# A change to a kernel

A Trainium2 kernel in raw Bass. Each change is traced through the code before it is run; then its result is given, and at the end why.

## The inputs

From the reference program:

~~~python
D_MODEL = 1024
BATCH = 1
SEQ = 1024
DEPTH = 2
GRID_W = 64
Q_BLOCK = 128
HEAD_DIM = 64
EPS = 1e-6
ROPE_THETA = 10000.0
A_HEADS = 8
A_KV_HEADS = 2
A_GROUPS = A_HEADS // A_KV_HEADS
A_Q = A_HEADS * HEAD_DIM
A_KV = A_KV_HEADS * HEAD_DIM
A_OUT = A_Q
B_HEADS = 8
B_NOPE = 64
B_ROPE = 32
B_V = 64
B_Q_LORA = 256
B_KV_LORA = 128
B_OUT = B_HEADS * B_V
C_HEADS = 16
C_KV_HEADS = 4
C_GROUPS = C_HEADS // C_KV_HEADS
C_Q = C_HEADS * HEAD_DIM
C_KV = C_KV_HEADS * HEAD_DIM
WINDOW = 128
EVEN_IN = A_Q + 2 * A_KV + A_OUT + B_Q_LORA + B_KV_LORA + B_ROPE + B_OUT
EVEN_MIX = A_OUT + B_OUT
ODD_IN = C_Q + 2 * C_KV + C_Q
ODD_MIX = C_Q
N_EVEN = (DEPTH + 1) // 2
N_ODD = DEPTH // 2
DEPTH_2 = 1
CHUNK = 64
D_MIX = D_MODEL
D_LRU = D_MIX // 2
LRU_BLOCKS = 8
LRU_BLOCK = D_LRU // LRU_BLOCKS
CONV_WIDTH = 4
LRU_C = 8.0
GLA_HEADS = 4
GLA_DV = (D_MIX - D_LRU) // GLA_HEADS
GLA_DK = GLA_DV // 2
GLA_K = GLA_HEADS * GLA_DK
GLA_V = GLA_HEADS * GLA_DV
GATE_RANK = 16
GATE_TAU = 16.0
def setup_inputs(seed=0):
    out = dict(first_inputs(seed))
    for name, value in second_inputs(seed + 1).items():
        if name != "x":
            out[name + "_2"] = value
    return out
def setup_inputs(seed=0):
    import zlib
    import numpy as np
    out = dict(_drawn_inputs(seed))
    spreads = {}
    factors = {'norm_w': 8.0,
     'a_q_norm': 8.0,
     'a_k_norm': 8.0,
     'b_q_lora_norm': 8.0,
     'b_kv_lora_norm': 8.0,
     'c_sink': 8.0,
     'norm1_2': 2.899,
     'lru_ba_2': 36.326,
     'lru_bi_2': 32.542,
     'gla_b_alpha_2': 8.0,
     'gla_norm_2': 6.818,
     'norm2_2': 4.29,
     'final_norm_2': 7.767,
     'conv_b_2': 3.217}
    for name, (base, spread) in spreads.items():
        noise = np.random.default_rng([zlib.crc32(name.encode()), seed]).standard_normal(out[name].shape)
        drawn = base * np.exp(spread * noise) if base else spread * noise
        out[name] = __import__('jax').numpy.asarray(drawn.astype(out[name].dtype))
    for name, factor in factors.items():
        out[name] = (out[name] * factor).astype(out[name].dtype)
    return out
~~~

## The kernel

This version passes the check below. Parts that the changes do not touch are left out, as marked.

~~~python
from contextlib import ExitStack
import numpy as np
import concourse.bass as bass
from concourse import mybir
F32 = mybir.dt.float32
F32R = mybir.dt.float32r
ALU = mybir.AluOpType
ACT = mybir.ActivationFunctionType
AX_X = mybir.AxisListType.X
P = 128
SEQ = 1024
DM = 1024
TT = SEQ // P
DT = DM // P
HALF = 512
HD = 64
# ... lines 17 to 22 left out
C_HEADS, C_KV = 16, 4
# ... lines 24 to 29 left out
WIN = 3 * P
E_Q, E_K, E_V, E_GA, E_CQ, E_CKV, E_KR, E_GB = 0, 512, 640, 768, 1280, 1536, 1664, 1696
O_Q, O_K, O_V, O_G = 0, 1024, 1280, 1536
S_LX, S_LG, S_Q, S_K, S_V, S_G, S_Z = 0, 512, 1024, 1280, 1536, 2048, 2560
def shape_constants():
# ... lines 35 to 47 left out
    at = angles(tok, B_ROPE)
    ang_b = np.tile(np.concatenate([at, at]), (4, 1))
    rel = np.arange(WIN)[None, :] - P - np.arange(P)[:, None]
    away = np.where(np.abs(rel) <= P, -np.abs(rel), -1e30).astype(f)
    slopes = (2.0 ** (-8.0 * np.arange(1, C_HEADS + 1, dtype=f) / C_HEADS)).astype(f)
    slopes = np.tile(slopes[None, :], (P, 1))
# ... lines 54 to 56 left out
    at, where = 0, {}
# ... lines 58 to 61 left out
class Signal:
    def __init__(self, sem, known):
        self.sem, self.known, self.n, self.values = sem, known, 0, {}
    def up(self, *key, by=1):
        self.n += by
        self.values[key] = self.n
        return self.sem, by
    def landed(self, *key):
        return self.up(*key, by=16)
    def at(self, *key):
        return self.sem, (1 if self.known is None else self.known[key])
    def all_so_far(self):
        return self.sem, self.n
    def steps(self, *names):
        return [Step(self, name) for name in names]
# ... lines 77 to 79 left out
    def up(self, *key):
        return self.chain.up(self.name, *key)
    def at(self, *key):
        return self.chain.at(self.name, *key)
def rows(i, n=P):
    return slice(i * n, (i + 1) * n)
def halves(h):
    return slice(h * HALF, (h + 1) * HALF)
def build(nc, d, where, known):
    pe, act, dve, pool, sp = nc.tensor, nc.scalar, nc.vector, nc.gpsimd, nc.sync
    ctx = ExitStack()
    signals = {}
    def signal(name):
        signals[name] = Signal(ctx.enter_context(nc.semaphore(name)), known[name] if known else None)
        return signals[name]
    BASE = 16512
    def place(name, kb, shape, dt=F32):
        return nc.alloc_sbuf_tensor_at(name, shape, dt, offset=BASE + int(kb * 1024))
    def const(name):
        a, n = where[name]
        return d["consts"][:, a:a + n]
    ps = ctx.enter_context(nc.psum_tensor("ps", [P, 8, HALF], F32))
    def pair(b, r=slice(0, P)):
        return ps[r, b:b + 2, :].rearrange("p b n -> p (b n)")
    MOD = place("MOD", 0, [P, 48])
    COLA = place("COLA", 0.25, [P, P])
    COLB = place("COLB", 0.75, [P, 48])
    GS = place("GS", 1.0, [P, 2, DT])
# ... lines 108 to 118 left out
    IDENT = place("IDENT", 2.0625, [P, P])
    SM = place("SM", 2.5625, [P, 2, 3, TT])
    SLOPE = place("SLOPE", 2.75, [P, C_HEADS])
    SINK = place("SINK", 2.8125, [P, C_HEADS])
    NSINK = place("NSINK", 2.875, [P, C_HEADS])
    X = place("X", 3, [P, DT, SEQ])
    SQX = place("SQX", 35, [P, 3, SEQ])
    MIX = place("MIX", 79.5, [P, DT, SEQ])
    T1 = place("T1", 111.5, [P, 2, SEQ])
# ... lines 128 to 130 left out
    HH = place("HH", 143.5, [P, DT, SEQ], F32R)
    HL = place("HL", 175.5, [P, DT, SEQ], F32R)
# ... lines 133 to 135 left out
    FIRST = Stage(X, SQX, HH, HL)
# ... lines 137 to 142 left out
    def tile(*args, **more):
        tiles.append(Tile(*args, **more))
        return len(tiles) - 1
    def cols(w, c0, m=P):
        v = w.rearrange("(k p) n -> p k n", p=P)
        return lambda dst: [(dst, v[:, :, c0:c0 + m])]
# ... lines 149 to 156 left out
    w_high, w_low, w_used = signal("w_high"), signal("w_low"), signal("w_used")
    ev_act, ev_dve = signal("ev_act"), signal("ev_dve")
    def evicted(t):
        return (ev_act if tiles[t].gone == "act" else ev_dve).at(t)
    def sp_weights(t):
        if t >= 2:
            sp.wait_ge(*w_low.at(t - 2))
        raw, _, _ = places(t)
        for dst, src in tiles[t].pieces(raw):
            sp.dma_start(dst, src).then_inc(*w_loaded[t % 2].landed(t))
    def act_high(t):
        raw, high, _ = places(t)
        user = t - 2
        while user >= 0 and tiles[user].own:
            user -= 2
        act.wait_ge(*w_loaded[t % 2].at(t))
        if user >= 0:
            act.wait_ge(*w_used.at(user))
        act.activation(high[:, :, :], raw[:, :, :], ACT.Copy).then_inc(*w_high.up(t))
    def pool_low(t):
        raw, high, low = places(t)
        pool.wait_ge(*w_high.at(t))
        pool.tensor_tensor(low[:, :, :], raw[:, :, :], high[:, :, :].bitcast(F32), ALU.subtract).then_inc(*w_low.up(t))
    def pe_feature(t, k, high, low):
        s, w = t % 2, tiles[t]
        _, wh, wl = places(t)
# ... lines 183 to 194 left out
    def pe_tile(t, high, low, made=None, beside=None):
        for k in range(tiles[t].kt):
            if made:
                pe.wait_ge(*made(k))
            pe_feature(t, k, high, low)
            if beside:
                beside(k)
    def pe_two_tiles(first, second, high, low, made):
        for k in range(DT - 2):
            pe.wait_ge(*made(k))
            pe_feature(first, k, high, low)
            pe_feature(second, k, high, low)
        for t in (first, second):
            for k in range(DT - 2, DT):
                pe.wait_ge(*made(k))
                pe_feature(t, k, high, low)
    def act_evict(t, dst, func=ACT.Copy, scale=1.0):
        act.wait_ge(*w_used.at(t))
        act.activation(dst, pair(2 * (t % 2), slice(0, tiles[t].out)), func, scale=scale).then_inc(*ev_act.up(t))
    even_in, odd_in, second_in = d["even_w_in"][0], d["odd_w_in"][0], d["w_in_2"][0]
# ... lines 215 to 222 left out
    def nope(i):
        def pieces(dst):
            v = dst.rearrange("p k (h e) -> p k h e", h=2)
            return [(v[:, k, :, :], uq[:, k, 2 * i:2 * i + 2, 0:B_NOPE]) for k in range(2)]
        return pieces
    def ropes(i):
        def pieces(dst):
            v = dst.rearrange("p k (h e) -> p k h e", h=4)
            return [(v[:, k, :, :], uq[:, k, 4 * i:4 * i + 4, B_NOPE:]) for k in range(2)]
        return pieces
    B_PARTS = [("n", 0), ("k", 0), ("r", 0), ("r", 1), ("n", 1), ("k", 1), ("n", 2), ("k", 2), ("n", 3), ("k", 3)]
    uk = d["b_w_uk"][0].rearrange("c h e -> c (h e)")
    B_PROJ = [tile(cols(uk, i * P), kt=1) if part == "k" else tile((nope if part == "n" else ropes)(i), kt=2)
              for part, i in B_PARTS]
    EVEN_FIRST, ODD_FIRST = own_places("EVEN_FIRST", 111.5, 115.5, 63), own_places("ODD_FIRST", 35, 39, 47)
# ... lines 238 to 245 stand in the diff
    S_KEY = [tile(cols(second_in, S_K + i * P)) for i in range(2)]
    S_VAL = [tile(cols(second_in, S_V + i * P)) for i in range(4)]
    S_QRY = [tile(cols(second_in, S_Q + i * P)) for i in range(2)]
    S_GATES = [tile(cols(second_in, c0 + i * P)) for c0 in (S_LG, S_G) for i in range(4)]
    S_OUT = [tile(cols(d["w_out_2"][0], i * P), gone="dve") for i in range(8)]
    def act_two_tiles(first):
        act_high(first)
        act_high(first + 1)
# ... lines 254 to 256 left out
    def act_square(n, f, buffer=None, gain=1.0, made=sq_made, summed=sq_summed, at=FIRST):
# ... lines 258 to 260 left out
        act.activation(buffer[:, f % 2, :], at.x[:, f, :], ACT.Square, scale=gain).then_inc(*made.up(n, f))
    def act_last_square(n, h, buffer=None, gain=1.0, made=sq_made, summed=sq_summed, at=FIRST):
        buffer, f = buffer or at.sq, DT - 1
        act.wait_ge(*summed.at(n, f - 2))
        act.activation(buffer[:, f % 2, halves(h)], at.x[:, f, halves(h)], ACT.Square, scale=gain).then_inc(*made.up(n, f, h))
    def dve_add_last_square(n, h, buffer=SQX, made=sq_made, summed=sq_summed):
# ... lines 267 to 269 left out
        dve.tensor_tensor(buffer[:, 2, halves(h)], buffer[:, 2, halves(h)], buffer[:, f % 2, halves(h)], ALU.add).then_inc(
# ... lines 271 to 278 left out
        for _ in range(n):
            pe.matmul(ps[:, bank, 0:P], IDENT[:, :], IDENT[:, :], start=True, stop=True)
    def pe_token_sums(n, bank, buffer=SQX, summed=sq_summed, by_halves=True):
# ... lines 282 to 295 left out
    def dve_spread(n, rc, at=FIRST, spot=None):
        spot = at.sq[:, 0, :] if spot is None else spot
        dve.wait_ge(*rc_made.at(n))
        for h in range(2):
            dve.tensor_copy(spot[:, halves(h)].rearrange("p (t n) -> p t n", t=4),
                            rc[:, 4 * h:4 * h + 4].unsqueeze(2).to_broadcast([P, 4, P])).then_inc(*spread_made.up(n, h))
    def pe_spread(n, at=FIRST, spot=None, bank=6):
        spot = at.sq[:, 0, :] if spot is None else spot
        for t in range(TT):
            if t % 4 == 0:
                pe.wait_ge(*spread_made.at(n, t // 4))
# ... lines 307 to 318 stand in the diff
                p = f - 1
# ... lines 320 to 332 stand in the diff
            act.activation(HH[:, f, :], mix(f), ACT.Copy).then_inc(*m_high.up(n, f))
    def dve_split_mix(n, mix):
        for f in range(DT):
            dve.wait_ge(*m_high.at(n, f))
            dve.tensor_tensor(HL[:, f, :], mix(f), HH[:, f, :].bitcast(F32), ALU.subtract).then_inc(*m_low.up(n, f))
    def dve_last_residual(t, gate=None, at=FIRST):
        f = DT - 1
        dve.wait_ge(*w_used.at(t))
        for h in range(2):
            dve.scalar_tensor_tensor(at.x[:, f, halves(h)], ps[:, 2 * (t % 2) + h, :], gate[:, f:f + 1] if gate is not None else 1.0,
                                     at.x[:, f, halves(h)], ALU.mult, ALU.add).then_inc(*(ev_dve.up(t) if h else ev_dve.up(t, 0)))
    def dve_residual(t, f, gate=None, at=FIRST):
        dve.wait_ge(*w_used.at(t))
        dve.scalar_tensor_tensor(at.x[:, f, :], pair(2 * (t % 2)), gate[:, f:f + 1] if gate is not None else 1.0, at.x[:, f, :],
                                 ALU.mult, ALU.add).then_inc(*ev_dve.up(t))
    def act_out_tiles(ts, n, more=None, at=FIRST):
# ... lines 349 to 377 left out
        for name, src, n in of:
# ... lines 379 to 393 left out
    x_turned, x_copied, x_spilled, x_back = signal("x_turned"), signal("x_copied"), signal("x_spilled"), signal("x_back")
# ... lines 395 to 439 left out
        for i, (dst, src) in enumerate(packs):
# ... lines 441 to 541 left out
    def act_modulate():
        act.wait_ge(*mod_made.at(0, "gain"))
        for f in range(DT):
            if f % 2 == 0:
# ... lines 546 to 548 left out
                act.activation(T1[:, 0, :], XN[:, f, :], ACT.Identity, bias=MOD[:, f:f + 1],
                               scale=GS[:, 0, f:f + 1]).then_inc(*act_scaled.up(f))
# ... lines 551 to 563 left out
    CQH, CQL = place("CQH", 35, [P, 2, SEQ], F32R), place("CQL", 15, [P, 2, SEQ], F32R)
    CKH, CKL = place("CKH", 23, [P, 1, SEQ], F32R), place("CKL", 27, [P, 1, SEQ], F32R)
# ... lines 566 to 582 left out
    def sp_swap(r, src, dst, parts, width=16):
# ... lines 584 to 615 left out
    def act_rope_copy(t, r, gain, rows_=slice(0, P), square=True, G=None):
# ... lines 617 to 643 left out
    def dve_rope_add(r, dst, cos, sin, rows_=slice(0, P)):
# ... lines 645 to 664 left out
    def pe_even_proj():
        def beside(j, k):
# ... lines 667 to 773 left out
        for j, (hi, lo, gain) in enumerate(((CQH[:, 0, :], CQL[:, 0, :], col["q_lora"][:, 0:1]),
                                            (CQH[:, 1, :], CQL[:, 1, :], col["q_lora"][:, 1:2]),
                                            (CKH[:, 0, :], CKL[:, 0, :], col["kv_lora"][:, 0:1]))):
# ... lines 777 to 858 left out
    QN, KN, QR = place("QN", 143.5, [P, 4, SEQ]), place("KN", 159.5, [P, 4, SEQ]), place("QR", 175.5, [P, 2, SEQ])
# ... lines 860 to 880 left out
    def act_query(D, h, piece):
# ... lines 882 to 888 left out
        else:
            src, at = QR[rows(h % 4, 32), h // 4, :], rope_parts_of(h)[piece - 3]
# ... lines 891 to 896 left out
    def rest_query(eng, D, h, piece):
# ... lines 898 to 907 left out
        else:
            src, parts = QR[rows(h % 4, 32), h // 4, :], rope_parts_of(h)
# ... lines 910 to 1006 left out
    def act_dense(D, beside=None):
# ... lines 1008 to 1043 left out
    def pool_dense(D, beside=None):
# ... lines 1045 to 1095 left out
    def act_attention_a():
        def beside(s):
# ... lines 1098 to 1108 left out
    def pool_attention_a():
        pool.wait_ge(*va_copied.at())
        pool.wait_ge(*w_used.at(EVEN_PROJ[-1]))
        def beside(s):
# ... lines 1113 to 1145 left out
    def pe_b_proj():
        pe.wait_ge(*e_done.at("A", N - 1))
        pe.wait_ge(*uv_low.at())
        for i, t in enumerate(B_PROJ):
            high, low = (CKH, CKL) if B_PARTS[i][0] == "k" else (CQH, CQL)
# ... lines 1151 to 1185 left out
    def dve_b_proj():
        for r in range(2):
            g, dst = BG[:, (r + 1) % 2, :], QR[:, r, :]
# ... lines 1189 to 1198 left out
    def act_attention_b():
        def beside(s):
# ... lines 1201 to 1208 left out
    def pool_attention_b():
        pool.wait_ge(*vb_copied.at(TT - 1))
        pool.wait_ge(*w_used.at(B_PROJ[-1]))
        def beside(s):
# ... lines 1213 to 1240 left out
    def pool_even_out():
        pool_in_turn()
        for t in EVEN_OUT[1:]:
            pool_low(t)
    def dve_even_out():
# ... lines 1246 to 1249 left out
        for f, t in enumerate(EVEN_OUT[:-1]):
            dve_residual(t, f, MOD[:, 16:24])
            dve_add_square(1, f)
        dve_last_residual(EVEN_OUT[-1], MOD[:, 16:24])
# ... lines 1254 to 1257 left out
        dve_spread(1, RC)
    QC, KC = place("QC", 3, [P, DT, SEQ]), place("KC", 35, [P, 2, SEQ])
# ... lines 1260 to 1334 stand in the diff
        dve.wait_ge(*soft.at("two"))
        dve.reciprocal(SP8[:, 3, :], SP8[:, 2, :]).then_inc(*soft.up("over"))
        dve.wait_ge(*soft.at("over"))
        dve.tensor_tensor(SP8[:, 4, :], SP8[:, 1, :], SP8[:, 3, :], ALU.mult).then_inc(*soft.up("z"))
        dve.wait_ge(*soft.at("z"))
        dve.tensor_tensor(SP8[:, 5, :], SP8[:, 4, :], SP8[:, 4, :], ALU.mult).then_inc(*soft.up("zz"))
        dve.memset(SP8[:, 6, :], 1.0 / (2 * terms + 1)).then_inc(*soft.up("sum", terms))
        dve.wait_ge(*soft.at("zz"))
        for k in range(terms - 1, -1, -1):
            dve.wait_ge(*soft.at("sum", k + 1))
            dve.tensor_tensor(SP8[:, 6, :], SP8[:, 6, :], SP8[:, 5, :], ALU.mult).then_inc(*soft.up("times", k))
            dve.wait_ge(*soft.at("times", k))
            dve.tensor_scalar(SP8[:, 6, :], SP8[:, 6, :], 1.0 / (2 * k + 1), None, ALU.add).then_inc(*soft.up("sum", k))
        dve.wait_ge(*soft.at("sum", 0))
        dve.tensor_tensor(SP8[:, 6, :], SP8[:, 6, :], SP8[:, 4, :], ALU.mult).then_inc(*soft.up("atanh"))
        dve.tensor_scalar(SP8[:, 7, :], lam, -1.0, 0.0, ALU.mult, ALU.max).then_inc(*soft.up("max"))
        dve.wait_ge(*soft.at("max"))
        dve.scalar_tensor_tensor(SP8[:, 7, :], SP8[:, 6, :], 2.0, SP8[:, 7, :], ALU.mult, ALU.add).then_inc(*soft.up("plus"))
# ... lines 1353 to 1361 stand in the diff
            dve.wait_ge(*c_key_high.at(0, r))
            dve.tensor_tensor(C_KL[0][rows(r, HD), :], KC[0:HD, 0, :], C_KH[0:HD, 0, :].bitcast(F32),
                              ALU.subtract).then_inc(*c_key_low0.up(0, r))
        for t in range(2):
            dve.wait_ge(*c_query_high.at(t))
            dve.tensor_tensor(C_QL[:, t, :], QC[:, t, :], C_QH[t][:, :].bitcast(F32), ALU.subtract).then_inc(
                *c_query_low0.up(t))
    NG = C_KV * TT
    NU = 2 * NG
    C_KH, C_QL = place("C_KH", 59, [P, C_KV, SEQ], F32R), place("C_QL", 3, [P, DT, SEQ], F32R)
    C_KL = [place(f"C_KL{i}", kb, [P, SEQ], F32R) for i, kb in enumerate((107.5, 149.75, 153.75, 157.75))]
    C_QH = [place(f"C_QH{i}", kb, [P, SEQ], F32R) for i, kb in enumerate((51, 55, 161.75, 165.75))]
    C_VS = place("C_VS", 169.75, [P, 2, TT, P], F32R)
    C_PTH, C_PTL = place("C_PTH", 177.75, [P, 2, 3, 4, P], F32R), place("C_PTL", 189.75, [P, 2, 3, 4, P], F32R)
    C_SB, C_PR = place("C_SB", 143.5, [P, 4, WIN + 1]), place("C_PR", 133.5, [P, 4, WIN + 1])
    C_OT, C_O2 = place("C_OT", 139.53125, [P, HALF]), [place("C_O20", 141.53125, [P, 2 * P]), place("C_O21", 117.75, [P, 2 * P])]
    AWAY, C_RID, C_G = place("AWAY", 75, [P, WIN]), place("C_RID", 76.5, [P, 2 * P]), place("C_G", 77.5, [P, 2, 2 * P])
    BF = [place("BF0", 111.5, [P, 4, WIN]), place("BF1", 127.5, [P, 4, WIN])]
    C_RS, C_RI, C_NM = (place(n, 117.5 + 0.03125 * i, [P, 2, 4]) for i, n in enumerate(("C_RS", "C_RI", "C_NM")))
    c_tables = signal("c_tables")
# ... lines 1382 to 1384 left out
    c_raised, c_high, c_moved, c_key_high, c_query_high, c_sink = signal("c_act").steps(
        "raised", "high", "moved", "key_high", "query_high", "sink")
    c_pool = signal("c_pool")
    c_mixed, c_wide, c_bias, c_v_high, c_values, c_key_low, c_query_low = c_pool.steps(
# ... lines 1389 to 1398 left out
    def pe_c_scores(u):
        g, p = u // 2, u % 2
        i, n = g // TT, g % TT
        lo, hi, _ = window(n)
# ... lines 1403 to 1407 left out
        high, low = C_QH[t % 4], C_QL[:, t, :]
# ... lines 1409 to 1416 left out
    def pe_c_turn(u):
        p = u % 2
        lo, hi, _ = window(u // 2 % TT)
# ... lines 1420 to 1427 left out
    def pe_c_spread(g):
# ... lines 1429 to 1431 left out
        for t in range(2):
            last = pe.transpose(ps[:, 7, rows(t)], C_RID[:, rows(t)], IDENT[:, :])
        last.then_inc(*c_spread.up(g))
    def pe_c_values(g):
        i, n = g // TT, g % TT
        lo, hi, _ = window(n)
# ... lines 1438 to 1442 left out
        for k in range(hi - lo):
            for m, pt in enumerate((C_PTH, C_PTL)):
                last = pe.matmul(ps[:, 6, :], C_VS[:, i % 2, lo + k, :], pt[:, g % 2, k, :, :].rearrange("p h n -> p (h n)"),
# ... lines 1446 to 1458 stand in the diff
                pe_c_spread((u - 3) // 2)
            if u % 2 == 0 and 4 <= u:
                pe_c_values((u - 4) // 2)
    def dve_c_bias(u, j):
        g, hd = u // 2, 2 * (u % 2) + j
# ... lines 1464 to 1469 left out
        if n == 0:
            dve.wait_ge(*c_bias.at(i, hd))
# ... lines 1472 to 1474 left out
    def of_pair(u, pt):
        lo, hi, _ = window(u // 2 % TT)
# ... lines 1477 to 1479 left out
    def dve_c_low(u):
        low, turned = of_pair(u, C_PTL)
        high, _ = of_pair(u, C_PTH)
        dve.wait_ge(*c_high.at(u))
        dve.tensor_tensor(low, turned, high.bitcast(F32), ALU.subtract).then_inc(*c_low.up(u))
# ... lines 1485 to 1487 left out
            dve.wait_ge(*c_wide.at(g - 2))
        dve.reciprocal(C_RI[:, g % 2, :], C_RS[:, g % 2, :]).then_inc(*c_inverse.up(g))
# ... lines 1490 to 1495 stand in the diff
                          ps[:, 7, 0:2 * P].rearrange("p (t n) -> p t n", t=2), mix_pair(i, n),
                          ALU.mult).then_inc(*c_gated.up(g))
    def dve_c_add(g):
# ... lines 1499 to 1501 left out
        for e in range(2):
            high, low = (x.rearrange("p (t e n) -> p e t n", t=2, e=2)[:, e]
                         for x in (ps[0:HD, 6, :], C_OT[0:HD, :]))
            last = dve.tensor_tensor(C_O2[g % 2][rows(e, HD), :].rearrange("p (t n) -> p t n", t=2), high, low, ALU.add)
        last.then_inc(*c_added.up(g))
    def dve_attention_c():
        dve.wait_ge(*c_sinks.at())
        for u in range(NU + 6):
# ... lines 1510 to 1517 left out
                dve_c_gate((u - 4) // 2)
            if u % 2 == 1 and 5 <= u < NU + 5:
# ... lines 1520 to 1532 stand in the diff
        if i:
            act.wait_ge(*c_raised.at(16 * i - 1, 1))
        act.activation(C_SB[:, :, WIN:WIN + 1], NSINK[:, 4 * i:4 * i + 4].unsqueeze(2), ACT.Copy).then_inc(*c_sink.up(i))
    def act_c_raise(u, j):
        g, hd = u // 2, 2 * (u % 2) + j
        lo, hi, _ = window(g % TT)
        c0 = WIN - (hi - lo) * P
# ... lines 1540 to 1542 left out
        act.activation(C_PR[:, hd, c0:WIN + 1], C_SB[:, hd, c0:WIN + 1], ACT.Exp, bias=C_NM[:, g % 2, hd:hd + 1], scale=-1.0,
                       accum_out=C_RS[:, g % 2, hd:hd + 1]).then_inc(*c_raised.up(u, j))
    def act_c_high(u):
        high, turned = of_pair(u, C_PTH)
        act.wait_ge(*c_turned.at(u))
        if u >= 4:
            act.wait_ge(*c_summed.at(u // 2 - 2))
        act.activation(high, turned, ACT.Copy).then_inc(*c_high.up(u))
    def act_c_move(g):
# ... lines 1552 to 1558 stand in the diff
                act.wait_ge(*c_sink.at(u // 16))
            if u < NU:
# ... lines 1561 to 1567 left out
            if i < C_KV:
                if u % 16 == 5:
                    act_c_keys(i)
                elif u % 16 in (7, 9):
                    act_c_query(2 * i + (u % 16 - 7) // 2)
# ... lines 1573 to 1583 left out
    def pool_c_bias(i, hd):
        if i >= 2:
            pool.wait_ge(*c_biased.at(16 * (i - 1) - 1, 1))
        c_pool_in_turn()
        pool.tensor_scalar(BF[i % 2][:, hd, :], AWAY[:, :], SLOPE[:, 4 * i + hd:4 * i + hd + 1], None, ALU.mult).then_inc(
            *c_bias.up(i, hd))
    def pool_c_keys(i):
        base = (i % 2) * HD
        for r in range(2):
            pool.wait_ge(*c_key_high.at(i, 1))
            c_pool_in_turn()
            pool.tensor_tensor(C_KL[i][rows(r, HD), :], KC[base:base + HD, i // 2, :],
                               C_KH[base:base + HD, i, :].bitcast(F32), ALU.subtract).then_inc(*c_key_low.up(i, r))
    def pool_c_query(t):
        pool.wait_ge(*c_query_high.at(t))
        c_pool_in_turn()
        pool.tensor_tensor(C_QL[:, t, :], QC[:, t, :], C_QH[t % 4][:, :].bitcast(F32), ALU.subtract).then_inc(
            *c_query_low.up(t))
    def pool_c_wide(g):
# ... lines 1603 to 1606 left out
        pool.tensor_copy(C_RID[:, :].rearrange("p (h n) -> p h n", h=4),
                         C_RI[:, g % 2, :].unsqueeze(2).to_broadcast([P, 4, HD])).then_inc(*c_wide.up(g))
    def pool_c_mix(g):
        i, n = g // TT, g % TT
        mix = mix_pair(i, n)
        pool.wait_ge(*c_added.at(g))
        c_pool_in_turn()
# ... lines 1614 to 1620 stand in the diff
            if u % 2 == 0 and 2 <= u <= NU:
                pool_c_wide((u - 2) // 2)
# ... lines 1623 to 1625 left out
            if i < C_KV:
                if u % 16 in (1, 2, 3, 4):
                    pool_c_bias(i, u % 16 - 1)
# ... lines 1629 to 1634 left out
            elif u % 16 == 6 and u < NU:
                c_pool_in_turn()
                pool_low(ODD_OUT[0])
                pool.wait_ge(*w_low.at(ODD_OUT[0]))
# ... lines 1639 to 1642 left out
    def sp_odd_out():
        sp.wait_ge(*c_values.at(C_KV - 1))
# ... lines 1645 to 1664 left out
    def act_odd_out():
        act.wait_ge(*c_mixed.at(NG - 1))
        act_split_mix(1, mix_of)
        def gained(f, h=None):
            gain = col["final_norm"][:, f:f + 1]
# ... lines 1670 to 1820 left out
    def pe_second_proj():
        def beside(j, k):
# ... lines 1823 to 2036 left out
        dve_normalize(2, GAINS, None, turned="gained")
# ... lines 2038 to 2094 left out
        act_out_tiles(S_OUT, 3, more, at=LAST)
# ... lines 2096 to 2111 left out
        dve_last_residual(t, at=LAST)
# ... lines 2113 to 2117 left out
    NPAIR, NPROD, RING, HK, NPLAIN = D_FF // P, 7, 6, DT // 2, 2
# ... lines 2119 to 2122 left out
    WSR = place("WSR", 95, [P, RING, HK, P])
# ... lines 2124 to 2198 left out
        src = WSR[:, q % RING, :, :] if is_sum(j, o) else w_block(*plain_block(j, o))
# ... lines 2200 to 2334 left out
        for i, dst in enumerate({M3: (CG[:, N2], CU[:, N2]), M5: (CG[:, N1],), M2: (CU[:, N1],)}[o]):
# ... lines 2336 to 2428 left out
    def dve_add(j, name, after, dst, a, b, op=ALU.add, copied=None, waits=()):
# ... lines 2430 to 2435 left out
    def dve_after(j, o):
        bank = [ps[:, b, :] for b in range(4)]
# ... lines 2438 to 2637 left out
_INS = ["x", "c", "norm_w", "ada_w", "ada_b", "even_w_in", "a_q_norm", "a_k_norm", "b_q_lora_norm", "b_kv_lora_norm",
        "b_w_uq", "b_w_uk", "b_w_uv", "even_w_out", "odd_w_in", "c_sink", "odd_w_out", "final_norm", "norm1_2",
# ... lines 2640 to 2642 left out
def kernel(**inputs):
# ... lines 2644 to 2648 left out
    def program(known):
        nc = bacc.Bacc("TRN2", target_bir_lowering=False, num_devices=1)
# ... lines 2651 to 2656 stand in the diff
    r = run_bass_kernel_spmd(nc, [{f"in_{name}": a for name, a in arrays.items()}], core_ids=[0])
    return r.results[0]["out_x"]
~~~

## The check

Each version is built for the chip and then run in the instruction-level simulator with its race detector on. The run must end, and the outputs must be finite and agree with the reference within bounds. A version can fail by a data race, a semaphore race, a deadlock, NaN or inf, wrong values, a read of memory that it has not written, or a refusal by the build. The simulator fills memory that was never written with NaN and refuses most reads of bytes that still belong to an earlier tile. The race detector takes semaphore waits and drains, with what follows from them, as order. Queue order serves between TensorE's matmuls and transposes, except in the row-tile case below; on another engine it does not order a compute instruction's write after an earlier compute instruction's read, whatever the distance. It also counts as data races, when nothing orders them, two engines on one PSUM bank and 32-partition quadrant, reads included; two matmuls from different row tiles of one tiling mode into one bank and quadrant; and two Pool instructions in which different Q7 cores both read or both write the same 16 partitions, the cores being counted from each operand's start partition. A wait on an engine's compute instruction covers its earlier compute instructions. Most reads of SBUF or PSUM bytes last written under another tensor's name are refused, padding included.

## Change 1, to the kernel above

~~~diff
--- before.py
+++ after.py
@@ -238,8 +238,6 @@
     EVEN_OUT = [tile(cols(d["even_w_out"][0], i * P), gone="dve", own=None if i else EVEN_FIRST) for i in range(8)]
     KEYS_FIRST, LRU_FIRST = own_places("KEYS_FIRST", 59, 63, 67), own_places("LRU_FIRST", 67.25, 71.25, 75.25)
     ODD_KV = [tile(cols(odd_in, O_K + i * P), own=None if i else KEYS_FIRST) for i in range(4)]
-    ODD_Q = [tile(cols(odd_in, O_Q + i * P)) for i in range(8)]
-    ODD_GATES = [tile(cols(odd_in, O_G + i * P)) for i in range(8)]
     ODD_OUT = [tile(cols(d["odd_w_out"][0], i * P), gone="dve", own=None if i else ODD_FIRST) for i in range(8)]
     S_LRU = [tile(cols(second_in, S_LX + i * P), own=None if i else LRU_FIRST) for i in range(4)]
     S_Z16 = tile(cols(second_in, S_Z, 16), m=16, stacked=True)
@@ -307,12 +305,14 @@
             last = pe.transpose(pair(bank)[:, rows(t)], spot[:, rows(t)], IDENT[:, :])
         last.then_inc(*spread_turned.up(n))
     n_scaled, n_high, n_low = signal("n_scaled"), signal("n_high"), signal("n_low")
-    def dve_normalize(n, gain, shift, turned=None, at=FIRST):
+    def dve_normalize(n, gain, shift, turned=None, at=FIRST, plain=None):
         dve.wait_ge(*spread_turned.at(turned or n))
         for f in range(DT + 1):
             if f < DT:
                 if f >= 2:
                     dve.wait_ge(*n_low.at(n, f - 2))
+                    if plain:
+                        dve.wait_ge(*plain.at(f - 2))
                 dve.scalar_tensor_tensor(T1[:, f % 2, :], at.x[:, f, :], gain[:, f:f + 1], pair(6), ALU.mult,
                                          ALU.mult).then_inc(*n_scaled.up(n, f))
             if f:
@@ -320,13 +320,15 @@
                 dve.wait_ge(*n_high.at(n, p))
                 dve.scalar_tensor_tensor(at.low[:, p, :], T1[:, p % 2, :], shift[:, p:p + 1] if shift is not None else 0.0,
                                          at.high[:, p, :].bitcast(F32), ALU.add, ALU.subtract).then_inc(*n_low.up(n, p))
-    def act_normalize(n, shift, beside={}, at=FIRST):
+    def act_normalize(n, shift, beside={}, at=FIRST, plain=None):
         for f in range(DT):
             if f in beside:
                 beside[f]()
             act.wait_ge(*n_scaled.at(n, f))
             act.activation(at.high[:, f, :], T1[:, f % 2, :], ACT.Identity,
                            bias=shift[:, f:f + 1] if shift is not None else 0.0).then_inc(*n_high.up(n, f))
+            if plain:
+                plain(f)
     m_high, m_low = signal("m_high"), signal("m_low")
     def act_split_mix(n, mix):
         for f in range(DT):
@@ -1260,75 +1262,274 @@
     VC, VFC = place("VC", 43, [P, TT, C_KV * HD]), place("VFC", 51, [P, 2, SEQ])
     vc_turned, vc_copied = signal("vc_turned"), signal("vc_copied")
     soft = signal("soft")
-    ODD_PROJ = ODD_KV + ODD_Q + ODD_GATES
     GATE67 = place("GATE67", 103.5, [P, 26, SEQ])
     def mix_of(f):
         return GATE67[:, 25 * (f - 6), :] if f >= 6 else MIX[:, f, :]
     def mix_pair(i, n):
         return GATE67[:, 0:26:25, rows(n)] if i == C_KV - 1 else MIX[:, 2 * i:2 * i + 2, rows(n)]
+    NB, ORING, K1, K2, T_1, T_2 = 8, 4, slice(0, DT // 2), slice(DT // 2, DT), halves(0), halves(1)
+    ONE, TWO, THREE, FOUR, FIVE, SIX, SEVEN = range(1, 8)
+    O_ORDER = [(THREE, FIVE, TWO, SIX, FOUR, SEVEN, ONE)] * (NB - 1) + [(SEVEN, ONE, THREE, FIVE, TWO, SIX, FOUR)]
+    O_STEPS = [(j, o) for j in range(NB) for o in O_ORDER[j]]
+    O_SUMS = {FIVE: ((0, 0), (0, 1), ALU.add), TWO: ((1, 0), (1, 1), ALU.add), ONE: ((0, 0), (1, 1), ALU.add),
+              SEVEN: ((0, 1), (1, 1), ALU.subtract), SIX: ((1, 0), (0, 0), ALU.subtract)}
+    O_PLAIN = {THREE: (0, 0), FOUR: (1, 1)}
+    O_SHARES = {ONE: ((0, 0, 1), (1, 1, 1)), TWO: ((1, 0, 1), (1, 1, -1)), THREE: ((0, 1, 1), (1, 1, 1)),
+                FOUR: ((0, 0, 1), (1, 0, 1)), FIVE: ((0, 1, 1), (0, 0, -1)), SIX: ((1, 1, 1),), SEVEN: ((0, 0, 1),)}
+    EARLY, LATE = ODD_KV[2] % 2, ODD_KV[3] % 2
+    O_RAW = place("O_RAW", 79.5, [P, DT, SEQ])
+    O_HIGH = place("O_HIGH", 79.5, [P, DT, SEQ], F32R)
+    O_S3, O_S3R = place("O_S3", 59, [P, 2, DT // 2, HALF], F32R), place("O_S3R", 67, [P, DT // 2, HALF])
+    O_W = [[place("O_W00", 111.5, [P, DT, P]), place("O_W01", 115.5, [P, DT, P])],
+           [place("O_W10", 127.5 + 4 * LATE, [P, DT, P]), place("O_W11", 135.5 + 4 * LATE, [P, DT, P])]]
+    O_SLOT = (119.5, 123.5, 127.5 + 4 * EARLY, 135.5 + 4 * EARLY)
+    O_WH = [place(f"O_WH{i}", kb, [P, DT // 2, P], F32R) for i, kb in enumerate(O_SLOT)]
+    O_WL = [place(f"O_WL{i}", kb + 2, [P, DT // 2, P], F32R) for i, kb in enumerate(O_SLOT)]
+    O_WS = [place(f"O_WS{i}", kb + 2, [P, DT // 2, P]) for i, kb in enumerate(O_SLOT)]
+    GST = place("GST", 51, [P, 2, SEQ])
+    O_RSUM = {THREE: O_S3R[:, :, :], SIX: O_RAW[:, K1, T_2], FOUR: O_RAW[:, K2, T_1], ONE: O_RAW[:, K2, T_2], SEVEN: O_RAW[:, K1, T_1]}
+    O_X = {THREE: (O_S3[:, 0], O_S3[:, 1]), FIVE: (HH[:, K2, T_2], HL[:, K2, T_2]), TWO: (HH[:, K1, T_1], HL[:, K1, T_1]),
+           SIX: (HH[:, K1, T_2], HL[:, K1, T_2]), FOUR: (HH[:, K2, T_1], HL[:, K2, T_1]),
+           SEVEN: (O_HIGH[:, K1, T_2], O_HIGH[:, K1, T_1]), ONE: (O_HIGH[:, K2, T_1], O_HIGH[:, K2, T_2])}
+    ow_in, od_wsum, od_whigh, od_wlow, od_used = (signal("od_w_in"), signal("od_wsum"), signal("od_whigh"), signal("od_wlow"),
+                                              signal("od_used"))
+    od_raw, od_sum, od_high, od_low = signal("od_raw"), signal("od_sum"), signal("od_high"), signal("od_low")
+    od_copied, od_added = signal("od_copied"), signal("od_added")
+    gate_made, gates_out, gates_in = signal("gate_made"), signal("gates_out"), signal("gates_in")
+    def od_step(j, o):
+        return O_STEPS.index((j, o))
+    def od_end(j):
+        return len(O_ORDER[j]) * (j + 1) - 1
+    def od_sharers(j, g, n):
+        return [o for o in O_ORDER[j] if any(share[:2] == (g, n) for share in O_SHARES[o])]
+    def od_moved(j, o, g, n):
+        return (od_copied if od_sharers(j, g, n)[0] == o else od_added).at(j, o, g, n)
+    def od_whole(j, g, n):
+        return od_moved(j, od_sharers(j, g, n)[-1], g, n)
+    def od_out(j, g, n):
+        return GST[:, g, halves(n)] if j < C_KV else QC[:, 2 * (j - C_KV) + g, halves(n)]
+    def od_block(j, g, c):
+        return O_W[j % 2][g][:, (K1, K2)[c], :]
+    def sp_odd_pair(j):
+        if j >= 2:
+            sp.wait_ge(*od_wlow.at(od_end(j - 2)))
+        elif j == 1:
+            sp.wait_ge(*w_used.at(ODD_KV[3]))
+        else:
+            sp.wait_ge(*n_low.at(1, DT - 1))
+            sp.wait_ge(*od_raw.at(DT - 1))
+        c0 = O_G + 2 * P * j if j < C_KV else O_Q + 2 * P * (j - C_KV)
+        for g in range(2):
+            for dst, src in cols(odd_in, c0 + g * P)(O_W[j % 2][g][:, :, :]):
+                sp.dma_start(dst, src).then_inc(*ow_in.landed(j, g))
+    def sp_gates_out(j):
+        for g in range(2):
+            sp.wait_ge(*gate_made.at(j, g))
+            sp.dma_start(d["gates"][:, 2 * j + g, :], GST[:, g, :]).then_inc(*gates_out.landed(j, g))
+    def sp_gates_in():
+        for f in range(8):
+            if f == 0:
+                sp.wait_ge(*od_used.at(od_step(NB - 1, SEVEN)))
+                sp.wait_ge(*gates_out.at(C_KV - 1, 1))
+            elif f == 4:
+                sp.wait_ge(*od_used.at(od_step(NB - 1, ONE)))
+            elif f == 7:
+                sp.wait_ge(*od_used.at(od_end(NB - 1)))
+            sp.dma_start(mix_of(f), d["gates"][:, f, :]).then_inc(*gates_in.landed(f))
     def sp_odd_proj():
-        for t in ODD_PROJ[:3]:
+        for t in ODD_KV[:3]:
             sp_weights(t)
         sp.wait_ge(*ev_dve.at(EVEN_OUT[-1]))
         sp.dma_start(d["spill"], X[:, :, :]).then_inc(*x_spilled.landed(1))
-        for i, t in enumerate(ODD_PROJ[3:]):
-            sp_weights(t)
-            if i == 0:
-                sp.dma_start(AWAY[:, :], const("away")).then_inc(*c_tables.landed(0))
-                sp.dma_start(SLOPE[:, :], const("slopes")).then_inc(*c_tables.landed(1))
-                sp.dma_start(SINK[:, :], d["c_sink"][0:1, :].to_broadcast([P, C_HEADS])).then_inc(*c_tables.landed(2))
+        sp_weights(ODD_KV[3])
+        sp.dma_start(AWAY[:, :], const("away")).then_inc(*c_tables.landed(0))
+        sp.dma_start(SLOPE[:, :], const("slopes")).then_inc(*c_tables.landed(1))
+        sp.dma_start(SINK[:, :], d["c_sink"][0:1, :].to_broadcast([P, C_HEADS])).then_inc(*c_tables.landed(2))
+        for j in range(NB):
+            sp_odd_pair(j)
+            if 2 <= j < 2 + C_KV:
+                sp_gates_out(j - 2)
+        sp_gates_in()
+    def pe_odd_free(q):
+        j, o = O_STEPS[q]
+        for g, n, _ in O_SHARES[o]:
+            pe.wait_ge(*od_moved(j, o, g, n))
+    def pe_odd_product(q):
+        j, o = O_STEPS[q]
+        bank = q % 8
+        pe.wait_ge(*od_wlow.at(q))
+        if q >= 8:
+            pe_odd_free(q - 8)
+        elif bank < 4:
+            pe.wait_ge(*evicted(ODD_KV[2 + (bank // 2 != EARLY)]))
+        else:
+            pe.wait_ge(*vc_copied.at(bank // 2 - 2))
+        high, low = O_X[o]
+        for k in range(DT // 2):
+            if j == 0 and o in O_RSUM and k % 2 == 0:
+                pe.wait_ge(*od_low.at(o, k // 2))
+            for m, (w, x) in enumerate(((O_WH, high), (O_WH, low), (O_WL, high))):
+                last = pe.matmul(ps[:, bank, :], w[q % ORING][:, k, :], x[:, k, :], start=(k == 0 and m == 0),
+                                 stop=(k == DT // 2 - 1 and m == 2))
+        last.then_inc(*od_used.up(q))
     def pe_odd_proj():
-        pe_two_tiles(ODD_PROJ[0], ODD_PROJ[1], HH, HL, lambda k: n_low.at(1, k))
-        for i, t in enumerate(ODD_PROJ):
-            if i >= 2:
-                pe_tile(t, HH, HL)
-            if 4 <= i < 6:
-                f = i - 4
-                pe.wait_ge(*ev_act.at(ODD_KV[2 + f]))
+        pe_two_tiles(ODD_KV[0], ODD_KV[1], HH, HL, lambda k: n_low.at(1, k))
+        pe_tile(ODD_KV[2], HH, HL)
+        pe_tile(ODD_KV[3], HH, HL)
+        for q in range(len(O_STEPS)):
+            pe_odd_product(q)
+            if q < 2:
+                pe.wait_ge(*ev_act.at(ODD_KV[2 + q]))
                 for t in range(TT):
-                    last = pe.transpose(pair(4 + 2 * f)[:, rows(t)], VFC[:, f, rows(t)], IDENT[:, :])
-                last.then_inc(*vc_turned.up(f))
+                    last = pe.transpose(pair(4 + 2 * q)[:, rows(t)], VFC[:, q, rows(t)], IDENT[:, :])
+                last.then_inc(*vc_turned.up(q))
+    def act_odd_high(o):
+        for i in range(2):
+            act.wait_ge(*od_sum.at(o, i))
+            if o == THREE:
+                act.wait_ge(*w_used.at(ODD_KV[0]))
+            elif o in (SIX, FOUR):
+                act.wait_ge(*w_used.at(ODD_KV[3]))
+            else:
+                act.wait_ge(*od_low.at(SIX if o == SEVEN else FOUR, i))
+            c = slice(2 * i, 2 * i + 2)
+            act.activation(O_X[o][0][:, c, :], O_RSUM[o][:, c, :], ACT.Copy).then_inc(*od_high.up(o, i))
+    def act_odd_weight(q):
+        j, o = O_STEPS[q]
+        if o in O_SUMS:
+            act.wait_ge(*od_wsum.at(q))
+            src = O_WS[q % ORING][:, :, :]
+        else:
+            act.wait_ge(*ow_in.at(j, 1))
+            if q >= ORING:
+                act.wait_ge(*od_used.at(q - ORING))
+            else:
+                act.wait_ge(*w_used.at(ODD_KV[2]))
+                act.wait_ge(*w_low.at(ODD_KV[3]))
+            src = od_block(j, *O_PLAIN[o])
+        act.activation(O_WH[q % ORING][:, :, :], src, ACT.Copy).then_inc(*od_whigh.up(q))
+    def act_odd_copies(q):
+        j, o = O_STEPS[q]
+        act.wait_ge(*od_used.at(q))
+        for g, n, sign in O_SHARES[o]:
+            if od_sharers(j, g, n)[0] == o:
+                if j == 0:
+                    act.wait_ge(*vc_turned.at(1))
+                elif j < C_KV:
+                    act.wait_ge(*gates_out.at(j - 1, g))
+                else:
+                    act.wait_ge(*x_spilled.at(1))
+                act.activation(od_out(j, g, n), ps[:, q % 8, :], ACT.Copy, scale=float(sign)).then_inc(*od_copied.up(j, o, g, n))
+    def act_odd_gates(j):
+        for g in range(2):
+            for n in range(2):
+                act.wait_ge(*od_whole(j, g, n))
+            act.activation(GST[:, g, :], GST[:, g, :], ACT.Silu).then_inc(*gate_made.up(j, g))
     def act_odd_proj():
-        act_two_tiles(ODD_PROJ[0])
-        act_normalize(1, MOD[:, 24:32])
+        act_two_tiles(ODD_KV[0])
+        def plain(f):
+            act.activation(O_RAW[:, f, :], T1[:, f % 2, :], ACT.Identity, bias=MOD[:, 24 + f:25 + f]).then_inc(*od_raw.up(f))
+        act_normalize(1, MOD[:, 24:32], plain=plain)
+        act_high(ODD_KV[2])
         act.activation(SP8[:, 0, :], col["lambda"], ACT.Abs).then_inc(*soft.up("abs"))
         act.wait_ge(*soft.at("abs"))
         act.activation(SP8[:, 1, :], SP8[:, 0, :], ACT.Exp, scale=-1.0).then_inc(*soft.up("exp"))
-        def evict(i, t):
-            if i < 4:
-                act_evict(t, (KC, VFC)[i // 2][:, i % 2, :])
-            elif i < 12:
-                if i == 4:
-                    act.wait_ge(*x_spilled.at(1))
-                act_evict(t, QC[:, i - 4, :], scale=HD ** -0.5)
+        for i in range(2):
+            act_evict(ODD_KV[i], KC[:, i, :], scale=HD ** -0.5)
+        act_high(ODD_KV[3])
+        act_odd_high(THREE)
+        for q in range(ORING - 1):
+            act_odd_weight(q)
+        for i in range(2):
+            act_evict(ODD_KV[2 + i], VFC[:, i, :])
+        act_odd_high(SIX)
+        act_odd_high(FOUR)
+        act_odd_weight(ORING - 1)
+        act_odd_high(SEVEN)
+        act_odd_high(ONE)
+        for q, (j, o) in enumerate(O_STEPS):
+            s = q % len(O_ORDER[0])
+            if ORING <= q + ORING - 1 < len(O_STEPS):
+                act_odd_weight(q + ORING - 1)
+            if s == 0 and 1 <= j <= C_KV:
+                act_odd_gates(j - 1)
+            if s < 2 and j < C_KV:
+                continue
+            for p in range(3 if s == 2 and j < C_KV else 1):
+                act_odd_copies(q - (2 - p if s == 2 and j < C_KV else 0))
+            if j == NB - 1 and s == 3:
+                act_c_keys(0)
+            elif j == NB - 1 and s in (4, 5):
+                act_c_query(s - 4)
+    def pool_odd_sum(q):
+        j, o = O_STEPS[q]
+        if o not in O_SUMS:
+            return
+        a, b, op = O_SUMS[o]
+        pool.wait_ge(*ow_in.at(j, 1))
+        if q >= ORING:
+            pool.wait_ge(*od_used.at(q - ORING))
+        else:
+            pool.wait_ge(*w_used.at(ODD_KV[2]))
+            pool.wait_ge(*w_low.at(ODD_KV[3]))
+        pool.tensor_tensor(O_WS[q % ORING][:, :, :], od_block(j, *a), od_block(j, *b), op).then_inc(*od_wsum.up(q))
+    def pool_odd_low(q):
+        j, o = O_STEPS[q]
+        pool.wait_ge(*od_whigh.at(q))
+        src = O_WS[q % ORING][:, :, :] if o in O_SUMS else od_block(j, *O_PLAIN[o])
+        pool.tensor_tensor(O_WL[q % ORING][:, :, :], src, O_WH[q % ORING][:, :, :].bitcast(F32),
+                           ALU.subtract).then_inc(*od_wlow.up(q))
+    def pool_odd_proj():
+        for t in ODD_KV:
+            pool_low(t)
+        pool_odd_sum(0)
+        for q in range(len(O_STEPS)):
+            if q + 1 < len(O_STEPS):
+                pool_odd_sum(q + 1)
+            pool_odd_low(q)
+        pool.wait_ge(*od_wlow.at(od_end(NB - 1)))
+        pool.wait_ge(*c_tables.at(2))
+        for hd in range(4):
+            pool_c_bias(0, hd)
+            pool.wait_ge(*c_bias.at(0, hd))
+    def dve_odd_sum(o):
+        for i in range(2):
+            c, e = slice(2 * i, 2 * i + 2), slice(DT // 2 + 2 * i, DT // 2 + 2 * i + 2)
+            r11, r12, r21, r22 = O_RAW[:, c, T_1], O_RAW[:, c, T_2], O_RAW[:, e, T_1], O_RAW[:, e, T_2]
+            if o == THREE:
+                dve.wait_ge(*od_raw.at(DT // 2 + 2 * i + 1))
+                dve.wait_ge(*w_used.at(ODD_KV[0]))
+                a, b, op = r12, r22, ALU.subtract
+            elif o == SIX:
+                dve.wait_ge(*od_sum.at(THREE, i))
+                a, b, op = r11, r12, ALU.add
+            elif o == FOUR:
+                a, b, op = r21, r11, ALU.subtract
+            elif o == ONE:
+                dve.wait_ge(*od_sum.at(THREE, i))
+                a, b, op = r11, r22, ALU.add
             else:
-                if i == 12:
-                    act_c_keys(0)
-                elif i < 15:
-                    act_c_query(i - 13)
-                if i == 19:
-                    act.wait_ge(*w_used.at(t))
-                act_evict(t, mix_of(i - 12), ACT.Silu)
-        act_high(ODD_PROJ[2])
-        evict(0, ODD_PROJ[0])
-        evict(1, ODD_PROJ[1])
-        for i, t in enumerate(ODD_PROJ):
-            if i >= 2:
-                if i + 1 < len(ODD_PROJ):
-                    act_high(t + 1)
-                evict(i, t)
-    def pool_odd_proj():
-        for i, t in enumerate(ODD_PROJ):
-            pool_low(t)
-            if 12 <= i < 16:
-                pool.wait_ge(*w_low.at(t))
-                if i == 12:
-                    pool.wait_ge(*c_tables.at(2))
-                    pool.wait_ge(*n_low.at(1, DT - 1))
-                pool_c_bias(0, i - 12)
-                pool.wait_ge(*c_bias.at(0, i - 12))
-    def dve_odd_proj():
-        dve_normalize(1, GS[:, 1, :], MOD[:, 24:32])
+                for before in (SIX, FOUR, ONE):
+                    dve.wait_ge(*od_sum.at(before, i))
+                a, b, op = r21, r22, ALU.add
+            dve.tensor_tensor(O_RSUM[o][:, c, :], a, b, op).then_inc(*od_sum.up(o, i))
+    def dve_odd_low(o):
+        for i in range(2):
+            c = slice(2 * i, 2 * i + 2)
+            dve.wait_ge(*od_high.at(o, i))
+            dve.tensor_tensor(O_X[o][1][:, c, :], O_RSUM[o][:, c, :], O_X[o][0][:, c, :].bitcast(F32),
+                              ALU.subtract).then_inc(*od_low.up(o, i))
+    def dve_odd_adds(q):
+        j, o = O_STEPS[q]
+        for g, n, sign in O_SHARES[o]:
+            sharers = od_sharers(j, g, n)
+            i = sharers.index(o)
+            if i:
+                dve.wait_ge(*od_used.at(q))
+                dve.wait_ge(*od_moved(j, sharers[i - 1], g, n))
+                dve.tensor_tensor(od_out(j, g, n), od_out(j, g, n), ps[:, q % 8, :],
+                                  ALU.add if sign > 0 else ALU.subtract).then_inc(*od_added.up(j, o, g, n))
+    def dve_softplus():
         lam, terms = col["lambda"], 9
         dve.wait_ge(*soft.at("exp"))
         dve.tensor_scalar(SP8[:, 2, :], SP8[:, 1, :], 2.0, None, ALU.add).then_inc(*soft.up("two"))
@@ -1353,9 +1554,23 @@
         dve.wait_ge(*soft.at("plus"))
         for j, f in enumerate((-LRU_C, -2 * LRU_C, LRU_C)):
             dve.tensor_scalar(NSP[:, j, :], SP8[:, 7, :], f, None, ALU.mult).then_inc(*soft.up("scaled", j))
+    def dve_odd_proj():
+        dve_normalize(1, GS[:, 1, :], MOD[:, 24:32], plain=od_raw)
+        for o in (THREE, SIX, FOUR, ONE, SEVEN):
+            dve_odd_sum(o)
+            if o == SIX:
+                dve_odd_low(THREE)
+        dve_odd_low(SIX)
+        dve_odd_low(FOUR)
         for f in range(2):
             dve.wait_ge(*vc_turned.at(f))
             dve.tensor_copy(VC[:, :, rows(f)], pair(4 + 2 * f).rearrange("p (t n) -> p t n", t=TT)).then_inc(*vc_copied.up(f))
+        dve_odd_low(SEVEN)
+        dve_odd_low(ONE)
+        for q, (j, o) in enumerate(O_STEPS):
+            dve_odd_adds(q)
+            if q == od_end(1):
+                dve_softplus()
         dve.wait_ge(*c_tables.at(2))
         dve.tensor_scalar(NSINK[:, :], SINK[:, :], -1.0, None, ALU.mult).then_inc(*c_sinks.up())
         for r in range(2):
@@ -1446,13 +1661,20 @@
                                  start=(k == 0 and m == 0), stop=(k == hi - lo - 1 and m == 1))
         last.then_inc(*c_summed.up(g))
     def pe_attention_c():
-        pe.wait_ge(*vc_copied.at(1))
-        pe.wait_ge(*ev_act.at(ODD_PROJ[-2]))
+        last = len(O_STEPS)
+        def banks_free(*banks):
+            for q in range(last - 8, last):
+                if q % 8 in banks:
+                    pe_odd_free(q)
         for u in range(NU + 4):
+            if u == 0:
+                banks_free(0, 1)
             if u < NU:
                 pe_c_scores(u)
-            if u == 1:
-                pe.wait_ge(*ev_act.at(ODD_PROJ[-1]))
+            if u in (1, 2):
+                banks_free(2 * u, 2 * u + 1)
+            elif u in (3, 4):
+                banks_free((7, 6)[u - 3])
             if 1 <= u <= NU:
                 pe_c_turn(u - 1)
             if u % 2 == 1 and 3 <= u < NU + 3:
@@ -1490,6 +1712,9 @@
     def dve_c_gate(g):
         i, n = g // TT, g % TT
         dve.wait_ge(*c_spread.at(g))
+        if n == 0:
+            for t in range(2):
+                dve.wait_ge(*gates_in.at(2 * i + t))
         if g >= 2:
             dve.wait_ge(*c_mixed.at(g - 2))
         dve.tensor_tensor(C_G[:, g % 2, :].rearrange("p (t n) -> p t n", t=2),
@@ -1520,13 +1745,18 @@
                 dve_c_add((u - 5) // 2)
     def act_c_keys(i):
         base = (i % 2) * HD
+        if i == 0:
+            act.wait_ge(*od_used.at(od_step(NB - 1, THREE)))
         for r in range(2):
             act.activation(C_KH[rows(r, HD), i, :], KC[base:base + HD, i // 2, :], ACT.Copy).then_inc(*c_key_high.up(i, r))
     def act_c_query(t):
         if t >= 4:
             act.wait_ge(*c_scored.at(2 * (8 * (t // 2 - 2) + 7) + t % 2, 1))
         else:
-            act.wait_ge(*vc_turned.at(1))
+            for g in range(2):
+                act.wait_ge(*gates_out.at(C_KV - 1, g))
+        for n in range(2):
+            act.wait_ge(*od_whole(C_KV + t // 2, t % 2, n))
         act.activation(C_QH[t % 4][:, :], QC[:, t, :], ACT.Copy).then_inc(*c_query_high.up(t))
     def act_c_sinks(i):
         act.wait_ge(*c_sinks.at())
@@ -1552,7 +1782,7 @@
         act.wait_ge(*c_summed.at(g))
         act.activation(C_OT[0:HD, :], ps[HD:P, 6, :], ACT.Copy).then_inc(*c_moved.up(g))
     def act_attention_c():
-        act.wait_ge(*w_used.at(ODD_PROJ[-1]))
+        act.wait_ge(*od_used.at(od_end(NB - 1)))
         for u in range(NU + 5):
             if u % 16 == 0 and u < NU:
                 act_c_sinks(u // 16)
@@ -1614,7 +1844,7 @@
         pool.tensor_tensor(mix, C_O2[g % 2][:, :].rearrange("p (t n) -> p t n", t=2),
                            C_G[:, g % 2, :].rearrange("p (t n) -> p t n", t=2), ALU.mult).then_inc(*c_mixed.up(g))
     def pool_attention_c():
-        pool.wait_ge(*w_used.at(ODD_PROJ[-1]))
+        pool.wait_ge(*od_used.at(od_end(NB - 1)))
         pool.wait_ge(*vc_copied.at(1))
         pool_c_values(0)
         for u in range(NU + 6):
@@ -2651,6 +2881,7 @@
         d = {name: nc.dram_tensor(f"in_{name}", a.shape, F32, kind="ExternalInput").ap() for name, a in arrays.items()}
         d["out"] = nc.dram_tensor("out_x", (1, SEQ, DM), F32, kind="ExternalOutput").ap()
         d["spill"] = nc.dram_tensor("spill", (P, DT, SEQ), F32, kind="Internal").ap()
+        d["gates"] = nc.dram_tensor("gates", (P, DT, SEQ), F32, kind="Internal").ap()
         return nc, build(nc, d, where, known)
     _, known = program(None)
     nc, _ = program(known)
~~~

### Trace

1. The hunks, in order.
- `ODD_Q` and `ODD_GATES` tiles go. 16 tiles leave, so the later parities stay.
- `dve_normalize` and `act_normalize` gain `plain`: an fp32 copy of each feature row, with extra waits before T1 is reused.
- The large hunk makes 8 pairs of output tiles by seven products each. It adds O_RAW/O_HIGH (79.5), O_S3 (59), O_W, four ring slots, GST (51), semaphores `od_*`, `ow_in`, `gate*`, and PSUM banks `q % 8`.
- `dve_softplus` becomes a function. `dve_odd_proj` makes sums, lows and adds.
- `pe_attention_c` waits on banks in groups. `dve_c_gate` waits `gates_in`. `act_c_keys` and `act_c_query` get new waits. ACT and Pool attention wait `od_used(od_end(7))`.
- A DRAM tensor `gates` is added.

2. Algebra. With A_gc the weight blocks and r_cn the input blocks, THREE = A00(r12-r22), FIVE = (A00+A01)r22, TWO = (A10+A11)r11, SIX = (A10-A00)(r11+r12), FOUR = A11(r21-r11), SEVEN = (A01-A11)(r21+r22), ONE = (A00+A11)(r11+r22). `O_SHARES` gives C00 = ONE+FOUR-FIVE+SEVEN, C01 = THREE+FIVE, C10 = TWO+FOUR and C11 = ONE-TWO+THREE+SIX, which are the right outputs. The scale `HD ** -0.5` moves from the queries to the keys, so scores keep their value.

3. Does SEVEN's sum read spoiled rows? FOUR has overwritten r21 with r21-r11, and ONE has overwritten r22 with r11+r22. SEVEN adds those two, giving r21+r22. Its three waits on SIX, FOUR and ONE put the write over r11 after its readers. This is correct.

4. Names and buffers. O_HIGH shares bytes with O_RAW. SEVEN's high goes to K1,T_2, where SIX's sum lived, after `od_low.at(SIX, i)`; its low replaces its own sum in place. ONE does the same with FOUR's place. PE reads O_HIGH only after `od_low`. HH/HL K1,T_2 and K2,T_1 are rewritten after `w_used.at(ODD_KV[3])`. O_S3R at 67 to 75 waits `w_used.at(ODD_KV[0])`, which releases KEYS_FIRST's low. Closed.

5. Ring and weights. O_W[0] at 111.5 to 119.5 replaces T1 after `n_low.at(1, 7)` and `od_raw.at(7)`, both of T1's readers. Slots 0 to 3 wait on `w_used(ODD_KV[2])` and `w_low(ODD_KV[3])`. For q=4, slot 0 waits `od_used(0)`. O_WS and O_WL share a place, and the subtraction writes over its own source. The line giving `places` is left out, so the raw slots rest on the new offsets alone.

6. Progress. ACT at step q prepares weight q+3, needing `od_used(q-1)`. PE at q-1 needs the moves of q-9, which ACT and DVE made earlier. For j<4, ACT skips copies at s=0 and 1, then at s=2 does `q-2`, `q-1`, `q`; that lag is less than eight banks. ACT's j=1 copies wait `gates_out(0, g)`; SP issues those after pair 2, which needs only `od_wlow(6)`. No cycle appears in the printed lines.

7. Banks, first trips. q=0 is THREE in bank 0, q=1 is FIVE in bank 1, q=2 is TWO in bank 2. With order THREE, FIVE, TWO, SIX, FOUR, SEVEN, ONE, the sharers are: (0,0) FIVE, FOUR, SEVEN, ONE; (0,1) THREE, FIVE; (1,0) TWO, FOUR; (1,1) THREE, TWO, SIX, ONE.
FIVE therefore has one output that ACT moves, (0,0), and one that DVE adds, (0,1). Both read `ps[:, q % 8, :]`, bank 1, all 128 partitions.

8. What orders those two reads? ACT's side is `act.wait_ge(*od_used.at(q))`, the `vc_turned` wait, then `act.activation(od_out(j, g, n), ps[:, q % 8, :], ...)`. DVE's side is `dve.wait_ge(*od_used.at(q))` and `od_moved(j, sharers[i - 1], g, n)`. For (0,1) the previous sharer is THREE, so DVE waits on `od_copied(0, THREE, 0, 1)`, value 1. ACT's FIVE copy is `od_copied` value 3. DVE does not wait for 3, and ACT waits for no `od_added`. ACT and DVE are thus free to read bank 1 together. TWO repeats it on bank 2: ACT copies (1,0), value 4, while DVE adds (1,1) after THREE's (1,1), value 2.

9. Could another wait join them? The `gates_out` wait for j≥1 concerns the previous pair's GST. At j=4 and later ACT copies FIVE as soon as `od_used` comes and `x_spilled` is met, and DVE has the same `od_used` gate. In the last pair, ONE (q=50, bank 2) has DVE adding (0,0) and ACT copying (1,1), again unjoined. The Trainium skill's PSUM page says that two engines on one bank and quadrant collide even when both read, and asks for semaphore guards by bank and quadrant. The check counts this as a data race. The finding stands.

10. Semaphores, briefly. `ow_in` serves pair 0 and pair 1, and SP issues pair 1 after `w_used(ODD_KV[3])` without seeing pair 0 land. A wait for 32 could in principle be filled by pair 1's increments. `gates_out` at g=0 and `gates_in` per row have the same form. The Trainium skill's DMA page warns that shared in-flight counts can pass early. This is a second risk, a semaphore race, if the simulator does not keep DMAs of one queue in order.

11. Attention. C_KH at 59 waits for the last THREE, and C_KL0 at 107.5 follows from it, since ONE precedes THREE in the last order. C_QH0/1 at 51 wait for both last `gates_out`. GATE67 row 25 waits for `od_end(7)`. `banks_free(0, 1)` and its successors cover all eight banks. These close.

12. Weighing. The arithmetic and placement are sound. The unordered ACT and DVE reads of one bank recur in all eight pairs and breach the stated check directly. The shared DMA counts come a little earlier in time but depend on how DMA order is taken. The forecast is a data race on PSUM, with a semaphore race as the rival.

Verdict before the run: it fails with a data race (chance of passing: 13 in 100).

### Result

The version failed with a semaphore race.

~~~text
SemaphoreRace: SP (I-556) increments semaphore 187:od_w_in from 32 to 48 and is not ordered after Activation (I-16297)'s wait for it >= 32, which can be met by SP (I-553) (incremented it to 16), SP (I-554) (incremented it to 32) and also by SP (I-554) (incremented it to 32) and this update: on hardware the wait may pass after either.
~~~

## Trying a fix

Step 10 found it: I-553 and I-554 are pair 0's loads, I-556 pair 1's first (32 to 48), I-16297 ACT's wait for 32. Each later load needs its predecessors landed, likewise on `gates_out` and `gates_in`; step 8's PSUM reads need joining too.

~~~diff
--- before.py
+++ after.py
@@ -1319,4 +1319,6 @@
             sp.wait_ge(*n_low.at(1, DT - 1))
             sp.wait_ge(*od_raw.at(DT - 1))
+        if j:
+            sp.wait_ge(*ow_in.at(j - 1, 1))
         c0 = O_G + 2 * P * j if j < C_KV else O_Q + 2 * P * (j - C_KV)
         for g in range(2):
@@ -1327,4 +1329,5 @@
             sp.wait_ge(*gate_made.at(j, g))
             sp.dma_start(d["gates"][:, 2 * j + g, :], GST[:, g, :]).then_inc(*gates_out.landed(j, g))
+            sp.wait_ge(*gates_out.at(j, g))
     def sp_gates_in():
         for f in range(8):
@@ -1337,4 +1340,5 @@
                 sp.wait_ge(*od_used.at(od_end(NB - 1)))
             sp.dma_start(mix_of(f), d["gates"][:, f, :]).then_inc(*gates_in.landed(f))
+            sp.wait_ge(*gates_in.at(f))
     def sp_odd_proj():
         for t in ODD_KV[:3]:
@@ -1528,4 +1532,7 @@
                 dve.wait_ge(*od_used.at(q))
                 dve.wait_ge(*od_moved(j, sharers[i - 1], g, n))
+                for a, b, _ in O_SHARES[o]:
+                    if od_sharers(j, a, b)[0] == o:
+                        dve.wait_ge(*od_copied.at(j, o, a, b))
                 dve.tensor_tensor(od_out(j, g, n), od_out(j, g, n), ps[:, q % 8, :],
                                   ALU.add if sign > 0 else ALU.subtract).then_inc(*od_added.up(j, o, g, n))
~~~

Pair j now loads after pair j-1 has landed, and each gate transfer after the one before, so no wait can borrow a later increment. DVE's adds follow ACT's copies from the same bank; those copies need only earlier adds, so no cycle appears. No semaphore or space is added. The remaining risk is an overlap or ordering fault in the left-out placement and attention lines, which the first message may have hidden. Chance of passing: 77 in 100.

The patched version passed the check.

The run confirms that the patched set passes (not run on a chip); it tested no hunk alone, so it does not show that step 8's reads would have been reported. "Each later load needs its predecessors landed" is too strong: a pair's second load needs no such wait, and a semaphore per parity would also do. The fault is cured with more order than needed: consecutive pairs' loads, and the gate transfers, no longer overlap.

## Why change 1 failed

The deciding rule: an increment that a wait did not count must come after that wait or after the increments it counted. Before the change `sp_weights` kept it: `w_loaded[t % 2]` counted by parity, and `sp.wait_ge(*w_low.at(t - 2))` put each load after its predecessor's use. On a chip, the Trainium skill's DMA page says, shared counts can pass early over stale data; this kernel's were not run there.

The trace in hindsight. Step 10 found the cause but made it depend on whether the simulator keeps one queue's DMAs in order. Without a wait, nothing orders these loads across the 16 DMA engines, so that condition should have been dropped. Step 12 then ranked it second although it conceded that the counts "come a little earlier in time". The printed code already settled it: `w_used.at(ODD_KV[3])` releases pair 1 without `ow_in`, while `act_odd_weight(0)` still has to wait for 32.

The finding of steps 7 to 9 holds from the code: in the first pair ACT copies one share of FIVE and DVE adds another from bank 1, unordered. One detail of step 9 is wrong: "At j=4 and later ACT copies FIVE" is false for the last pair, where SEVEN and THREE come before FIVE and DVE adds both of its shares; there the unordered reads are those of ONE, THREE and TWO. The message reports no bank conflict, and no run shows whether one would have been reported next. In the patched version `dve_odd_adds` first waits on `od_copied` for the shares that ACT copies from the same product.

Step 10's doubt about `gates_out` and `gates_in` was also sound; the patched version lets each of their transfers land before the next is issued.

To carry over. When several DMAs count on one semaphore, check for each wait whether a DMA that it does not count can be issued before that wait has passed and before the DMAs it counts have landed; if it can, its increments can fill the count, and issue order on the queue does not help.
